# A change to a kernel

A Trainium2 kernel in Tile. Each change is traced through the code before it is run; then its result is given, and at the end why.

## The inputs

From the reference program:

~~~python
D_MODEL = 1024
BATCH = 1
SEQ = 1024
DEPTH = 2
GRID_W = 64
CTX_LEN = 256
N_EVEN = (DEPTH + 1) // 2
N_ODD = DEPTH // 2
D_FF = -(-8 * D_MODEL // (3 * 256)) * 256
RMS_EPS = 1e-6
FOURIER_CH = D_MODEL // 2
FOURIER_GROUPS = 4
FOURIER_GDIM = FOURIER_CH // FOURIER_GROUPS
HY_CH = D_MODEL - FOURIER_CH
HY_ORDER = 2
HY_SHORT = 3
HY_BANDS = 16
HY_EMB = 1 + 2 * HY_BANDS
HY_FILTER_HID = 64
HY_FAST_DECAY = 0.3
HY_SLOW_DECAY = 1.5
HY_DECAY_TARGET = 1e-2
AB_IN = FOURIER_CH + (HY_ORDER + 1) * HY_CH
NA_HEADS = 16
NA_HEAD_DIM = D_MODEL // NA_HEADS
NA_KH_MAX = 8
NA_KW = 16
NA_QCOLS = NA_KW
NA_KCOLS = 2 * NA_KW
kernel_name = "hybrid_fnet_hyena_natten_dit"
_drawn_inputs = setup_inputs
def setup_inputs(seed: int = 0) -> dict:
    key = jax.random.key(seed)
    ks = jax.random.split(key, 26)
    D = D_MODEL
    def nrm(k, shape, s):
        return jax.random.normal(k, shape, jnp.float32) * s
    return {
        "x": nrm(ks[0], (BATCH, SEQ, D), 1.0),
        "c": nrm(ks[1], (BATCH, D), 1.0),
        "ctx": nrm(ks[2], (BATCH, CTX_LEN, D), 1.0),
        "c_ctx": nrm(ks[3], (D,), 1.0),
        "ada_w": nrm(ks[4], (DEPTH, D, 6 * D), 0.5 * D ** -0.5),
        "ada_b": nrm(ks[5], (DEPTH, 6 * D), 0.02),
        "norm1_g": 1.0 + nrm(ks[6], (DEPTH, D), 0.02),
        "norm2_g": 1.0 + nrm(ks[7], (DEPTH, D), 0.02),
        "ffn_w_gate": nrm(ks[8], (DEPTH, D, D_FF), D ** -0.5),
        "ffn_w_up": nrm(ks[9], (DEPTH, D, D_FF), D ** -0.5),
        "ffn_w_down": nrm(ks[10], (DEPTH, D_FF, D), D_FF ** -0.5),
        "ab_w_in": nrm(ks[11], (N_EVEN, D, AB_IN), D ** -0.5),
        "ab_w_out": nrm(ks[12], (N_EVEN, FOURIER_CH + HY_CH, D), D ** -0.5),
        "hy_conv_w": nrm(ks[13], (N_EVEN, HY_SHORT, (HY_ORDER + 1) * HY_CH), HY_SHORT ** -0.5),
        "hy_conv_b": nrm(ks[14], (N_EVEN, (HY_ORDER + 1) * HY_CH), 0.02),
        "hy_f_w1": nrm(ks[15], (N_EVEN, HY_EMB, HY_FILTER_HID), HY_EMB ** -0.5),
        "hy_f_b1": nrm(ks[16], (N_EVEN, HY_FILTER_HID), 0.02),
        "hy_f_freq": 1.0 + nrm(ks[17], (N_EVEN, HY_FILTER_HID), 0.02),
        "hy_f_w2": nrm(ks[18], (N_EVEN, HY_FILTER_HID, HY_FILTER_HID), HY_FILTER_HID ** -0.5),
        "hy_f_b2": nrm(ks[19], (N_EVEN, HY_FILTER_HID), 0.02),
        "hy_f_w3": nrm(ks[20], (N_EVEN, HY_FILTER_HID, 2 * HY_ORDER * HY_CH), HY_FILTER_HID ** -0.5),
        "hy_bias": nrm(ks[21], (N_EVEN, HY_ORDER, HY_CH), 0.5),
        "na_w_qkv": nrm(ks[22], (N_ODD, D, 3 * D), D ** -0.5),
        "na_w_out": nrm(ks[23], (N_ODD, D, D), D ** -0.5),
        "na_rpb": nrm(ks[24], (N_ODD, NA_HEADS, 2 * NA_KH_MAX - 1, 2 * NA_KW - 1), 0.1),
        "final_g": 1.0 + nrm(ks[25], (D,), 0.02),
    }
def setup_inputs(seed=0):
    import zlib
    import numpy as np
    out = dict(_drawn_inputs(seed))
    spreads = {}
    factors = {'norm1_g': 8.0,
     'norm2_g': 6.653,
     'hy_conv_b': 8.0,
     'hy_f_w1': 3.333,
     'hy_f_b1': 8.0,
     'hy_f_freq': 8.0,
     'hy_f_w2': 2.947,
     'hy_f_b2': 8.0,
     'hy_f_w3': 3.165,
     'na_rpb': 8.0,
     'final_g': 2.813}
    for name, (base, spread) in spreads.items():
        noise = np.random.default_rng([zlib.crc32(name.encode()), seed]).standard_normal(out[name].shape)
        drawn = base * np.exp(spread * noise) if base else spread * noise
        out[name] = __import__('jax').numpy.asarray(drawn.astype(out[name].dtype))
    for name, factor in factors.items():
        out[name] = (out[name] * factor).astype(out[name].dtype)
    return out
~~~

## The kernel

This version passes the check below. Parts that the changes do not touch are left out, as marked.

~~~python
import math
from contextlib import ExitStack, nullcontext
import numpy as np
import concourse.bass as bass
import concourse.tile as tile
from concourse import mybir
from concourse.masks import make_identity
F32 = mybir.dt.float32
F32R = mybir.dt.float32r
F16 = mybir.dt.float16
BF16 = mybir.dt.bfloat16
AF = mybir.ActivationFunctionType
ALU = mybir.AluOpType
AX = mybir.AxisListType.X
MUL, ADD, SUB, MAX, MIN = ALU.mult, ALU.add, ALU.subtract, ALU.max, ALU.min
P = 128
D = 1024
KB = D // P
LAT = 1024
# ... lines 20 to 22 left out
NEG = -1.0e30
# ... lines 24 to 26 left out
OFF = {0: 0, 1: 512, 3: 512, 4: 768}
KSTART = (0, 8, 24, 32)
# ... lines 29 to 47 left out
def _blk(m):
    kk, n = m.shape
    return m.reshape(kk // P, P, n).transpose(1, 0, 2)
def hyena_consts(L):
    f = np.float32
    H = L // 2
# ... lines 54 to 92 left out
        for j, part in enumerate(_parts16(m)):
# ... lines 94 to 97 left out
def fourier_consts(L):
    H = L // 2
# ... lines 100 to 116 left out
    _, c, s, _ = fourier_consts(LAT)
    fc = np.zeros((2, 4, 2, P, 512), np.float32)
    for i, m in enumerate((c, s)):
        for j, part in enumerate(_hilo(m)):
            fc[i, :, j] = part.reshape(4, P, 512)
    out["fc_l"] = fc
    _, c, s, _ = fourier_consts(CTX)
# ... lines 124 to 162 left out
class Builder:
# ... lines 164 to 188 left out
    def S4(self, dt=F32, w=1024):
        return self.p4.tile([P, w], dt, tag="s4", name=self.nm("s4"))
    def S2(self, dt=F32, w=512):
        return self.p2.tile([P, w], dt, tag="s2", name=self.nm("s2"))
    def G(self, dt=F32, w=512):
        return self.pg.tile([P, w], dt, tag="g", name=self.nm("g"))
# ... lines 195 to 201 left out
    def PS(self):
        self.pk = (self.pk + 1) % self.banks
        return self.PQ() if self.pk >= 6 else self.pp.tile([P, 512], F32, tag="ps", name=self.nm("ps"))
    def PP(self):
        return self.pp.tile([P, 512], F32, tag="ps", name=self.nm("ps"))
# ... lines 207 to 216 left out
    def ldr(self, out, in_):
        self.last_ldr = self.nc.gpsimd.dma_start(out, in_).ins
    def tap(self, name, ap):
        if self.taps is not None and name in self.taps:
# ... lines 221 to 223 left out
    def mm(self, o, l, r, st, sp):
        self.nc.tensor.matmul(o, l, r, start=st, stop=sp)
    def split(self, src, hi, lo, pool=False):
        nc = self.nc
        self.last_hi = nc.scalar.copy(hi, src).ins
        eng = nc.gpsimd if pool else nc.vector
        self.last_lo = eng.tensor_tensor(lo, src, hi.bitcast(F32), SUB).ins
# ... lines 231 to 268 left out
        acc = {pc: self.PS() for pc in pcs}
# ... lines 270 to 279 left out
        for pc in (0, 1):
# ... lines 281 to 333 left out
        ps = self.PP()
# ... lines 335 to 408 left out
        if pc not in self.sq:
# ... lines 410 to 413 left out
    def rms_begin(self, pc, accs=None, c0=0):
# ... lines 415 to 417 left out
        ps = self.PS() if self.banks == 8 else self.PQ()
# ... lines 419 to 427 left out
    def rms_end(self, pc, c, copy=True):
# ... lines 429 to 433 left out
        ps = self.PS() if self.banks == 8 else self.PQ()
# ... lines 435 to 462 left out
        for pc, r in zip(pcs, self.rms(pcs)):
# ... lines 464 to 494 left out
        for sq, c0, cw in (("l", 0, 512), ("c", 512, 128)):
# ... lines 496 to 545 left out
    def filter_sum(self, sq, o, raw):
        nc = self.nc
        nb = 4 if sq == "l" else 1
        if sq == "l":
            acc = self.S4()
            for b in range(nb):
                t, x = acc if b == 0 else self.S4(), self.S4()
# ... lines 553 to 567 left out
        ps = self.PS()
# ... lines 569 to 577 left out
    def filter_spectrum(self, sq, o, raw):
# ... lines 579 to 587 left out
        nc.scalar.copy(fh[0][0:1, :], re[0:1, :])
        nc.vector.tensor_tensor(fh[1][0:1, :], re[0:1, :], fh[0][0:1, :].bitcast(F32), SUB)
        m0, m1 = self.mask[:, 0:1], self.mask[:, 1:2]
        fpi = self.PS()
        alt, one = self.alt[:, 2:4], self.alt[0:1, 0:2]
        fr0 = self.S2()
        def operands():
            for i in range(4):
                for b in range(nb):
# ... lines 597 to 607 left out
                    self.split(t, xh, xl)
                    yield xh, xl, self.cmat(2 * nb * P, a["ff_" + sq][i, b])
            yield None
        ops = operands()
        nxt = next(ops)
        for i in (0, 1, 2, 3):
            cls, eo = i % 2, i // 2
            accs = [self.PS() for _ in range(nb)]
            for b in range(nb):
# ... lines 617 to 621 left out
                nxt = next(ops)
# ... lines 623 to 636 left out
            for fb in range(nb):
# ... lines 638 to 641 left out
                nc.scalar.copy(t, accs[fb])
# ... lines 643 to 647 left out
        for _ in tot:
            pass
    def short_conv(self, acc, hb, inv):
# ... lines 651 to 656 left out
        for pc in (0, 1, 2):
# ... lines 658 to 660 left out
            nc.scalar.activation(t[:, :w], acc[pc][:, :w], AF.Identity, scale=w1, bias=bb)
# ... lines 662 to 666 left out
    def in_proj(self, u, fill):
# ... lines 668 to 676 left out
        sums, cols = self.sums_of, self.wcol
        staged, scales, ready = {}, {}, {}
        def stage(k):
            if k < 16:
                staged[k] = self.S4()
# ... lines 682 to 698 left out
        for k, nb in enumerate(order):
# ... lines 700 to 708 left out
            if nb < 4:
                self.p01 = [self.S2(), self.S2()]
                for pc in PCS:
                    t = self.S2(F32, 256) if pc == 2 else self.p01[pc]
                    w = WID[pc]
                    nc.scalar.mul(t[:, :w], acc[pc][:, :w], inv)
# ... lines 715 to 727 left out
            else:
                cb = hb - 8
                t = self.S4()
# ... lines 731 to 737 left out
    def hy_forward(self, sq, o):
        nc, a = self.nc, self.a
        PS, T = (self.PS, self.T) if sq == "l" else (self.PQ, self.T)
        nb = 4 if sq == "l" else 1
        H = nb * P
        ab = self.ab[sq]
        tr = {}
        for b in range(nb):
            for s in (0, 1):
                ps = PS()
# ... lines 748 to 751 left out
                self.split(ps, hi, lo)
# ... lines 753 to 755 left out
        for cls in (0, 1):
            for fb in range(nb):
                spec = []
                for i, s in ((cls, cls), (2 + cls, 1 - cls)):
                    mt = self.cmat(2 * H, a["vf_" + sq][i, fb], None, False)
                    mh, ml = mt[:, :H], mt[:, H:]
                    ps = PS()
                    for b in range(nb):
                        sl = slice(b * P, (b + 1) * P)
# ... lines 765 to 768 left out
                    spec.append(ps)
# ... lines 770 to 778 left out
                for kind, (x0, x1, op) in enumerate((((c, fr), (s, g), SUB), ((c, g), (s, fr2), ADD))):
# ... lines 780 to 783 left out
                    if nb == 4:
                        key = (kind, cls, fb // 2)
                        if key not in Y:
                            Y[key] = (self.S4(F32R), self.S4(F32R))
# ... lines 788 to 791 left out
                    self.split(t0, hi, lo)
                yield
    def hy_inverse(self, sq, o, y):
        nc, a = self.nc, self.a
        PS, T = (self.PS, self.T) if sq == "l" else (self.PQ, self.T)
        nb = 4 if sq == "l" else 1
        H = nb * P
# ... lines 799 to 802 left out
        for h in range(H // hw):
            if sq == "l":
                acc = [PS() for _ in range(4)]
            else:
                acc = [t[:, j:j + 256] for t in (PS(), PS()) for j in (0, 256)]
            mats = [(part, fi, i, fb) for part, fams in ((0, (0, 3)), (1, (1, 2))) for fi, i in enumerate(fams)
                    for fb in range(0, nb, 2)]
            ms = {}
            def product(part, fi, i, fb, cb):
                kind, cls = (0, i) if i < 2 else (1, i - 2)
                cs = slice(cb * P, (cb + 1) * P)
                for f in range(fb, min(fb + 2, nb)):
                    m = ms[(i, fb)][:, (f % 2) * 512:(f % 2) * 512 + 512]
                    if nb == 4:
                        yh, yl = (q[:, (f % 2) * 512:(f % 2) * 512 + 512][:, cs] for q in Y[(kind, cls, f // 2)])
                        first, last = fi == 0 and f == 0, fi == 1 and f == nb - 1
                        sl = slice(part * 256, part * 256 + 256)
                    else:
                        yh, yl = (q[:, cs] for q in Y[(kind, cls, 0)])
                        first, last = fi == 0 and part == 0, fi == 1 and part == 1
                        sl = slice(0, 256)
                    self.mm(acc[cb][:, sl], yh, m[:, 0:256], first, False)
                    self.mm(acc[cb][:, sl], yh, m[:, 256:512], False, False)
                    self.mm(acc[cb][:, sl], yl, m[:, 0:256], False, last)
            for part, fi, i, fb in mats:
                ms[(i, fb)] = self.cmat(min(nb, 2) * 512, a["vi_" + sq][h, i, :, fb:fb + min(nb, 2)],
                                        lambda t: t.rearrange("p (f c) -> p f c", c=512), False, True)
                if sq == "l":
                    for cb in range(4):
                        product(part, fi, i, fb, cb)
# ... lines 833 to 838 left out
            for cb in range(4):
# ... lines 840 to 860 left out
                else:
                    b = 4 + cb
                    for src, st, rev in ((v[:, :hw], n0, False), (v[:, hw:2 * hw], m0, True)):
# ... lines 864 to 870 left out
                        self.split(src, hi, lo)
                if sq == "c" and cb % 2:
                    yield
    def folded(self, p0, p1, H, q, qn, po_eng):
        nc = self.nc
        pe, po, pm = self.T(), self.T(), self.T(F32, 129)
        rv = p1[:, 1:H][:, ::-1]
        nc.vector.tensor_tensor(pe[:, 1:H], p0[:, 1:H], rv, ADD)
        nc.vector.tensor_tensor(pe[:, 0:1], p0[:, 0:1], p1[:, 0:1], ADD)
        po_eng.tensor_tensor(po[:, 1:H], p0[:, 1:H], rv, SUB)
# ... lines 881 to 884 left out
        nc.vector.tensor_reduce(q, pv[:, 0], axis=AX, op=ADD)
        nc.vector.tensor_reduce(qn, pv[:, 1], axis=AX, op=ADD)
        prs = []
        for src, w in ((pe, H), (po, H), (pm, P)):
            hi, lo = self.S2(F32R, w), self.S2(F32R, w)
            self.split(src[:, :w], hi, lo)
            prs.append((hi, lo))
        return prs
    def channels(self, prs, cg, nb, PS):
        outs = []
        for src, off, nbk in ((prs[0], 0, nb), (prs[1], 128, nb), (prs[2], 0, 1)):
            dh, dl = self.S2(F32R, nbk * P), self.S2(F32R, nbk * P)
            for b0 in range(0, nbk, 2):
                bs = range(b0, min(b0 + 2, nbk))
                ps = PS()
                for b in bs:
                    o = ps[:, (b - b0) * 256:(b - b0) * 256 + 256]
                    sl = slice(b * P, (b + 1) * P)
# ... lines 903 to 908 left out
                self.split(v, dv[0], dv[1])
            outs.append((dh, dl))
        return outs
    def fourier_load(self, sq):
        cg = self.S2(F32R)
        self.ldr(cg[:, :256], self.a["cg_" + sq][0])
        self.ldr(cg[:, 256:], self.a["cg_" + sq][1])
# ... lines 916 to 918 left out
    def middle(self, cgf, q, qn, mid, PS):
        nc = self.nc
        nc.vector.tensor_tensor(q, q, qn, SUB)
        ps = PS()
        self.mm(ps[:, 0:4], cgf, q, True, True)
        nc.vector.tensor_copy(mid, ps[:, 0:4])
    def fourier_front(self):
# ... lines 926 to 929 left out
        for g in range(4):
            new = self.folded(*self.p01, 512, q[:, g:g + 1], qn[:, g:g + 1], self.nc.gpsimd)
            yield
            if prs is not None:
# ... lines 934 to 936 left out
        self.middle(cgf, q, qn, self.mid, self.PS)
    def fourier_send(self, prs, cg, g):
        c = 0
        for parts in self.channels(prs, cg, 4, self.PS):
            for t in parts:
                w = t.shape[1]
                self.ldr(self.fd[g][:, c:c + w], t.bitcast(F32))
                c += w
        yield
    def fourier_out(self, oe, oo, raw, H, T):
# ... lines 947 to 949 left out
        nc.scalar.copy(so[:, :H], oo)
# ... lines 951 to 958 left out
    def fourier_l(self, y):
        nc, a = self.nc, self.a
        mats, ops = {}, {}
        def load_ops(g):
# ... lines 963 to 965 left out
            ops[g] = (t[0:2], t[2:4], (t[4][:, :P], t[4][:, P:]))
        load_ops(0)
        yield
        for i in (0, 1):
            for b in range(4):
                m = self.S4(F32R)
                self.ldr(m[:, :512], a["fc_l"][i, b, 0])
                self.ldr(m[:, 512:], a["fc_l"][i, b, 1])
# ... lines 974 to 976 left out
        for g in range(4):
            ae, ao, am = ops.pop(g)
            ye, yo = self.PS(), self.PS()
            for b in range(4):
                sl = slice(b * P, (b + 1) * P)
                m = mats[(0, b)]
                if b == 0:
                    for j, (xh, xl) in ((0, (ae[0][:, sl], ae[1][:, sl])), (1, am)):
                        c0 = slice(j * 256, j * 256 + 256)
                        c1 = slice(512 + j * 256, 512 + j * 256 + 256)
                        self.mm(ye[:, c0], xh, m[:, c0], j == 0, False)
                        self.mm(ye[:, c0], xl, m[:, c0], False, False)
                        self.mm(ye[:, c0], xh, m[:, c1], False, False)
# ... lines 990 to 999 left out
            raw = self.S4()
# ... lines 1001 to 1003 left out
            for pc in (0, 1):
                self.split(raw[:, 512 * pc:512 * pc + 512], y.ap(0, g, pc), y.ap(1, g, pc))
            yield
    def fourier_c(self, y):
# ... lines 1008 to 1010 left out
        for i in range(3):
            m = self.S2(F32R)
            self.ldr(m[:, :256], a["fc_c"][i, 0])
            self.ldr(m[:, 256:], a["fc_c"][i, 1])
            mats[i] = m
        raws = []
        for g in range(4):
# ... lines 1018 to 1030 left out
            raws.append(raw)
            yield
        self.middle(cgf, q, qn, mid, self.PQ)
        for g in range(4):
            nc.vector.tensor_copy(raws[g][:, P:P + 1], mid[:, g:g + 1])
            self.split(raws[g][:, :256], y.ap(0, g, 2), y.ap(1, g, 2))
    def out_proj(self, wname, y, groups, h, l, m, after, fill):
# ... lines 1038 to 1040 left out
        def fetch():
            if todo:
                ready.append(self.weights(a[wname][todo.pop(0)]))
# ... lines 1044 to 1056 left out
    def pair(self, key):
        if self.spare is None:
            t = self.S4(F16, 2048)
# ... lines 1060 to 1069 left out
    def operand_scale(self, l, m, conds):
# ... lines 1071 to 1075 left out
        for c in conds:
            for k in (0, 1):
                j = 2 * c + k
                sl = slice((m + k) * 8, (m + k) * 8 + 8)
                nc.vector.tensor_reduce(v[:, j:j + 1], self.ada[(l, c)][:, sl], axis=AX, op=MAX,
# ... lines 1081 to 1097 left out
    def qkv_sums(self):
        a = self.a
        self.qs = self.C(44)
# ... lines 1101 to 1104 left out
        for j, k in enumerate((32, 33, 34, 35, *range(32), *range(36, 44))):
            t = self.S4()
            self.ldr(t, src[k])
            self.abs_sums([t], self.qs[:, k:k + 1])
# ... lines 1109 to 1111 left out
    def first_scales(self, l):
        keys = [(l, i, m) for i in range(l + 1) for m in (0, 1)]
        n, k = len(keys), 3 * len(self.wsc)
        q = self.qs[:, 32 + 4 * l:36 + 8 * l]
        s, inv = self.scale_cols(q, self.wcol, k, n)
        for j, key in enumerate(keys):
            self.wsc[key] = (s[:, j:j + 1], inv[:, j:j + 1])
    def qkv_scales(self):
        nc = self.nc
        bounds = self.over_partitions(self.qs[:, :32].rearrange("p (i k) -> p i k", k=1))
        t = self.C(8)
        nc.vector.tensor_reduce(t[:, :4], bounds.rearrange("p (i k) -> p i k", k=8), axis=AX, op=MAX)
# ... lines 1124 to 1131 left out
        self.qinv, self.oinv = c[:, 0:1], c[:, 1:2]
    def over_partitions(self, sums):
# ... lines 1134 to 1136 left out
        with self.nc.allow_low_precision(reason="a bound, within a factor of two"):
            self.nc.vector.tensor_reduce(sb, sums, axis=AX, op=ADD)
        ps = self.PS()
# ... lines 1140 to 1145 left out
    def scale_cols(self, sums, cols, k, n=1):
        nc = self.nc
        ps = self.over_partitions(sums.rearrange("p (i k) -> p i k", i=n))
# ... lines 1149 to 1153 left out
    def wino_first(self, h, l, m, r):
        nc = self.nc
        self.X, self.raw, self.spare = {}, {}, None
        for j in range(4):
            for b in (j, j + 4):
# ... lines 1159 to 1162 left out
                nc.scalar.activation(hi, t, AF.Identity, bias=sh)
# ... lines 1164 to 1166 left out
    def wino_second(self, h, l, m, r):
# ... lines 1168 to 1171 left out
        def out(key, j, src):
            hi, lo = self.pair((key, j))
            nc.scalar.copy(hi, src)
# ... lines 1175 to 1180 left out
        for j in range(4):
# ... lines 1182 to 1185 left out
            ts.append([t11, t12, None, t21])
# ... lines 1187 to 1205 left out
        for j in range(4):
# ... lines 1207 to 1209 left out
            nc.scalar.activation(hi, t22, AF.Identity, bias=sh)
# ... lines 1211 to 1217 left out
    def wino_weights(self, key, done=None, half=None):
# ... lines 1219 to 1223 left out
        if half is not None:
            for x in src:
                for c in (0, 512):
                    st.append(half())
                    self.ld(st[-1], x[:, c:c + 512])
            a11, a12, a21, a22 = st
        else:
            st = [self.pw.tile([P, 1024], F32, tag="ws", name=self.nm("ws")), self.S4()]
# ... lines 1232 to 1238 left out
        w = self.first_row(st[0], scale) if done is None else done
# ... lines 1240 to 1254 left out
        op("S4", s4)
        yield w
    def wino_steps(self, w, tile, ctile=None):
        nc = self.nc
        def prod(ps, a, b, first):
            for j in range(4):
                (wh, wl), (xh, xl) = w[a], self.X[(b, j)]
                sl = slice(j * P, (j + 1) * P)
                for x, y in ((wh, xh), (wh, xl), (wl, xh)):
                    nc.tensor.matmul(ps, x[:, sl], y, start=first and j == 0 and x is wh and y is xh,
                                     stop=j == 3 and x is wl, skip_group_check=True)
        def snap(ps, tile=tile):
            t = tile()
            nc.scalar.copy(t, ps)
            return t
        pa = self.PS()
# ... lines 1271 to 1273 left out
        pc = self.PS()
# ... lines 1275 to 1277 left out
        pb = self.PS()
# ... lines 1279 to 1289 left out
        prod(pb, "S4", "B22", False)
# ... lines 1291 to 1300 left out
    def ffn(self, l, u, h, hs, second, after, keep=None, begun={}):
# ... lines 1302 to 1304 left out
        sops = [{k: self.DR([P, 512]) for k in ("S1", "S2", "S3", "S4")} for _ in range(n2)]
        hidc = [self.DR([P, 2, 256]) for _ in range(n2 if u is not None else 0)]
        nh = n2 - 2
        sums_of = self.sums_of
        def sums(i):
# ... lines 1310 to 1321 left out
            for k, x in (("S1", a22), ("S2", a11), ("S3", a21), ("S4", a12)):
                self.ldr(sops[i][k], x)
# ... lines 1324 to 1326 left out
        if u is not None:
            for fb in range(NFB):
# ... lines 1329 to 1337 left out
                self.ldr(hidc[fb // 2][:, fb % 2], t[:, :256])
# ... lines 1339 to 1344 left out
        def finish(i, gate):
# ... lines 1346 to 1357 left out
            for k, t in zip(BOPS, (b11, b21, t2, t1, b12, b22, t4)):
                self.ldr(bops[i][k], t)
        prev = None
        waiting = {}
        def fetch(i, m):
            b = begun.get((i, m))
            if i < n2 and (b is None or not b.whole):
# ... lines 1365 to 1368 left out
        for i in range(n2):
            g, up = begun.get((i, 0)), begun.get((i, 1))
            if g is None or not g.whole:
# ... lines 1372 to 1375 left out
            if g is None:
                g = Steps(self.wino_steps(w, self.G))
                g.to(1)
            if prev is not None:
# ... lines 1380 to 1383 left out
            if up is None:
# ... lines 1385 to 1405 left out
            t = self.G()
# ... lines 1407 to 1418 left out
    def down_scales(self, l, n):
        nc = self.nc
        dc = self.C(8)
        big, sw, sh, both, inv = dc[:, 0:2], dc[:, 2:3], dc[:, 3:4], dc[:, 4:5], dc[:, 5:6]
        bounds = self.over_partitions(self.sums_of.rearrange("p (i k) -> p i k", k=4))
        nc.vector.tensor_reduce(big[:, 0:1], bounds[:, :n], axis=AX, op=MAX)
        nc.vector.tensor_reduce(big[:, 1:2], bounds[:, n:], axis=AX, op=MAX)
        nc.vector.tensor_scalar(big, big, 1e-30, None, op0=MAX)
        nc.vector.reciprocal(dc[:, 2:4], big)
        nc.vector.tensor_tensor(both, sw, sh, MUL)
# ... lines 1429 to 1431 left out
        return sw, sh, both, gcol
    def down(self, l, scales, bops, sops, hidc, hs, h, todo, after, keep):
# ... lines 1434 to 1437 left out
        sw, sh, both, gcol = scales
        def operands(asrc, bsrc, last):
            f = self.S4()
# ... lines 1441 to 1443 left out
            if last:
                hi, lo = self.S4(F32R), self.S4(F32R)
                nc.scalar.activation(hi[:, :512], fa, AF.Copy, scale=both)
                nc.scalar.copy(hi[:, 512:], fb)
                nc.vector.scalar_tensor_tensor(lo[:, :512], fa, both, hi[:, :512].bitcast(F32), op0=MUL, op1=SUB)
                nc.vector.tensor_tensor(lo[:, 512:], fb, hi[:, 512:].bitcast(F32), SUB)
            else:
                t = self.S4(F16, 2048)
# ... lines 1452 to 1455 left out
        def prods(acc, ops, j, c0, c1, first, last):
            hi, lo = ops
            sl = slice(j * P, (j + 1) * P)
            xs = slice(512 + c0, 512 + c1)
            for k, (x, y) in enumerate(((hi, hi), (hi, lo), (lo, hi))):
                m = nc.tensor.matmul(acc[j][:, c0:c1], x[:, sl], y[:, xs], start=first and k == 0, stop=last and k == 2,
                                     skip_group_check=True)
            return m.ins
        def load_h(nbs, pc):
            for nb in nbs:
                if pc < 2 or nb % 2 == 0:
                    t = self.S2()
                    if pc < 2:
                        self.ldr(t, hs[nb][:, pc * 512:pc * 512 + 512])
                        h.put(0, nb, pc, t)
                    else:
                        for k in (0, 1):
                            self.ldr(t[:, k * 256:k * 256 + 256], hs[nb + k][:, 1024:])
                            h.put(0, nb + k, 2, t[:, k * 256:k * 256 + 256])
        def evict(acc, r, j, pc, final):
            nb = 4 * r + j
            n = WID[pc]
            c0 = OFF[pc] % 512 if pc > 2 else 0
            t = h.ap(0, nb, pc)
            nc.vector.scalar_tensor_tensor(t, acc[j][:, c0:c0 + n], gcol[:, nb:nb + 1], t, op0=MUL, op1=ADD)
# ... lines 1481 to 1484 left out
            elif final and j < 3:
                x = self.TK()
                nc.scalar.activation(x[:, :n], t, AF.Square)
                sq = self.sq[1][0][:, c0:c0 + n]
# ... lines 1489 to 1491 left out
        seq = (("A11", "B11", 0, 1, False), ("A12", "B21", 0, 1, True), ("S2", "T2", 0, 0, False), ("S1", "T1", 1, 0, False),
               ("S3", "T3", 1, 0, True), ("S4", "B22", 0, 0, True), ("A22", "T4", 1, 1, True))
# ... lines 1494 to 1498 left out
        for p, (ak, bk, r, pc, final) in enumerate(seq):
            acc = sets[p % 2]
            late = []
            for i in range(n2):
# ... lines 1503 to 1512 left out
                ops = operands(src, bops[i][bk], i >= n2 - 2)
                if p == 6 and i >= n2 - (4 if l else 3):
                    late.append((i, ops))
                else:
                    with self.follow(end):
                        for j in range(4):
                            m = prods(acc, ops, j, 0, 512, p in (0, 1, 3) and i == 0, i == n2 - 1)
# ... lines 1520 to 1522 left out
            for q in (3, 4) if l == 1 and p == 6 else (pc,):
                for j in range(4):
                    c0 = OFF.get(q, 0) % 512 if q > 2 else 0
                    for i, ops in late:
                        prods(acc, ops, j, c0, c0 + WID[q], False, i == n2 - 1)
# ... lines 1528 to 1535 left out
        if l == 0:
# ... lines 1537 to 1540 left out
            for kb in range(NFB):
# ... lines 1542 to 1546 left out
                with self.follow(self.last_ldr):
                    self.ldr(f, hidc[kb // 2][:, kb % 2])
                self.split(f, t[:, :256], t[:, 256:])
                f = self.pw.tile([P, 1024], F32, tag="ws", name=self.nm("ws")) if kb % 3 < 2 else self.S4()
                wh, wl = self.pair1()
                self.ld(f.rearrange("p (r k) -> p r k", r=2), w[kb].rearrange("r p k -> p r k"))
                self.split(f, wh, wl)
# ... lines 1554 to 1568 left out
    def halves_ahead(self):
        self.halves = {}
        self.first_scales(1)
        for b in range(KB):
            for n in ("wk", "wq"):
                st, t = self.S4(), self.S4(F16, 2048)
# ... lines 1575 to 1577 left out
                self.ldr(d, t)
                yield
        for b in range(KB):
            st, t = self.S4(), self.S4(F16, 2048)
# ... lines 1582 to 1584 left out
            self.ldr(d, t)
            yield
        nc = self.nc
        for i in (0, 1):
            for m in (0, 1):
                key = (1, i, m)
                st = [self.S4(), self.S4()]
# ... lines 1592 to 1596 left out
                t = self.S4(F16, 2048)
                self.half_split(st[0], scale, t[:, :1024], t[:, 1024:])
                self.ldr(d[0], t)
                def op(k, x):
                    t = self.S2(F16, 1024)
                    self.half_split(x, scale, t[:, :512], t[:, 512:])
                    self.ldr(d[1 + k, :, :1024], t)
# ... lines 1604 to 1622 left out
    def weights_ahead(self, key, w):
        for k, n in enumerate(("S2", "S1", "S3", "A22", "S4")):
# ... lines 1625 to 1627 left out
        for _ in range(3):
# ... lines 1629 to 1634 left out
    def values(self, u):
# ... lines 1636 to 1638 left out
        for tbs in ((0, 1, 2, 3), (4, 5, 6, 7, 8, 9)):
            for ch in range(2):
                acc = {tb: self.PS() for tb in tbs}
# ... lines 1642 to 1653 left out
                    yield
                for tb in tbs:
                    t = self.T()
                    nc.scalar.copy(t, acc[tb])
                    nc.vector.tensor_reduce(mx[:, ch * 10 + tb:ch * 10 + tb + 1], t, axis=AX, op=MAX,
                                            apply_absolute_value=True)
                    self.ld(self.vd[tb * P:(tb + 1) * P, ch * 512:(ch + 1) * 512], t)
        m1, m2 = self.C(1), self.C(1)
        self.vs, self.vsi = self.C(1), self.C(1)
        nc.vector.tensor_reduce(m1, mx, axis=AX, op=MAX)
        nc.gpsimd.partition_all_reduce(m2, m1, channels=P, reduce_op=bass.bass_isa.ReduceOp.max)
        nc.vector.tensor_scalar(m2, m2, 1e-30, None, op0=MAX)
        nc.vector.reciprocal(m1, m2)
        nc.vector.tensor_scalar(self.vs, m1, 8192.0, None, op0=MUL)
        nc.vector.tensor_scalar(self.vsi, m2, 1.0 / 8192.0, self.oinv, op0=MUL, op1=MUL)
        self.g2col = self.C(8)
# ... lines 1670 to 1676 stand in the diff
            acc[pc] = self.PQ()
            for kb in range(KB):
                for w, part in ((wh, 0), (wh, 1), (wl, 0)):
                    self.mm(acc[pc][:, :WID[pc]], w[:, kb * P:(kb + 1) * P], view(u.ap(part, kb, pc)),
                            kb == 0 and w is wh and part == 0, kb == KB - 1 and w is wl)
                yield WID[pc] / 1024
        def by_chunk(x):
            return x.rearrange("p (r h c) -> p h r c", r=8, h=4)
        def value(c):
            st = self.T()
            w = 512 if c < 4 else 256
            if c < 4:
                src = self.vd[0:LAT].rearrange("(g r w) c -> r w g c", g=4, r=4)
                for r in range(4):
                    self.ld(st[r * 32:r * 32 + 32].rearrange("p (g c) -> p g c", g=4),
                            src[r, KSTART[c]:KSTART[c] + 32, :, pr * P:(pr + 1) * P])
            else:
                self.ld(st[:, :w].rearrange("p (j c) -> p j c", j=2),
                        self.vd[LAT:LAT + CTX, pr * P:(pr + 1) * P].rearrange("(j p) c -> p j c", j=2))
            n = w // 64
            t = self.S4(F16, 2048) if c < 4 else self.S2(F16, 1024)
            v = t[:, :66 * n].rearrange("p (k c) -> p k c", c=66)
            lo = t[:, 66 * n:130 * n]
            src = st[:, :w].rearrange("p (k c) -> p k c", c=64)
            nc.gpsimd.memset(v[:, :, 64:65], 1.0)
            nc.scalar.activation(v[:, :, :64], src, AF.Copy, scale=self.vs)
            nc.vector.scalar_tensor_tensor(lo.rearrange("p (k c) -> p k c", c=64), src, self.vs, v[:, :, :64],
                                           op0=MUL, op1=SUB)
            vt.append((v, lo))
        if pr == 0:
            self.aw = self.halves_of("wk", 0)
        acc = {}
        wk = self.aw
        for pc in (0, 1, 2):
            for i, s in enumerate(lin(*wk, pc, acc)):
                if i == 3:
                    value(len(vt))
                if pc == 1 and i == 6:
# ... lines 1715 to 1730 stand in the diff
                if i == 3:
                    value(len(vt))
# ... lines 1733 to 1757 stand in the diff
        self.banks = 6
        n = sum(self.attn_prep(0, u))
        prep = (x for pr in range(1, 9) for x in (self.attn_prep(pr, u) if pr < 8 else fill))
        load = (x for pr in range(8) for x in self.attn_load(pr))
        items, done = [], 0
        ahead = 1
        for k in range(64 + ahead):
            it = next(load, None)
            if it is not None:
                items.append(it)
            for stage in range(3):
                i = k - ahead - stage
                if 0 <= i < 64:
                    next(items[i], None)
                while done < (k * 3 + stage + 5) * n / 24:
                    done += next(prep)
        for it in items[-2:]:
            for _ in it:
                pass
# ... lines 1777 to 1816 stand in the diff
            nc.gpsimd.tensor_tensor(lies[:, 512:], pc, lies[:, :512], SUB)
            nc.sync.dma_start_transpose(t.rearrange("p (j q) -> p j q", q=P), lies)
            pts[0] = t
        for k, src, n in ((1, bias[0], 3), (0, pc, 4), (2, bias[1], 3)):
            if k == 0 and turned:
                continue
            ps = self.PS()
            for j in range(n):
                nc.tensor.transpose(ps[:, j * P:(j + 1) * P], src[:, j * P:(j + 1) * P], self.ident)
            t = self.S2(F16, 1024)
            w = n * P
            nc.scalar.copy(t[:, :w], ps[:, :w])
            nc.vector.tensor_tensor(t[:, 512:512 + w], ps[:, :w], t[:, :w], SUB)
            pts[k] = t
        yield
        o = self.PS()
# ... lines 1833 to 1845 stand in the diff
                v, vl = vt[cv][0][:, k, :65], vt[cv][1][:, k * 64:k * 64 + 64]
                self.mm(oo, ph, v, n == 0, False)
                self.mm(oo[:, :64], ph, vl, False, False)
# ... lines 1849 to 1858 stand in the diff
        ps = self.PS()
        for c in range(4):
            nc.tensor.transpose(ps[:, c * P:(c + 1) * P], osb[:, c * P:(c + 1) * P], self.ident)
        t = self.TK(F16, 1024)
        nc.scalar.copy(t[:, :512], ps)
        nc.vector.tensor_tensor(t[:, 512:], ps, t[:, :512], SUB)
        self.ldr(self.od[pr][hf], t)
    def load_x(self, pc):
        a = self.a
        if pc == 2:
            tiles = []
            for i in range(4):
                t = self.S2()
                self.ld(t, a["ctx_t"][i])
                tiles += [t[:, :256], t[:, 256:]]
            return tiles
        tiles = []
        for b in range(KB):
            t = self.S2()
            self.ld(t, a["x_t"][b][:, pc * 512:pc * 512 + 512])
            tiles.append(t)
        return tiles
    def run(self):
# ... lines 1882 to 1894 left out
        def norms():
            rows = []
            for i in (8, 9, 0, 1, 2, 3, 4, 5, 6, 7):
                rows.append((i, self.S4()))
                self.ld(rows[-1][1], a["x_row"][i])
            yield
            sq = self.C(10)
            with self.follow(self.last_hi):
                for i, t in rows:
                    nc.scalar.activation(t, t, AF.Square, accum_out=sq[:, i:i + 1])
            nc.scalar.activation(sq, sq, AF.Sqrt, scale=1.0 / D, bias=self.eps)
            nc.vector.reciprocal(sq, sq)
            yield
            for pc in PCS:
                w = WID[pc]
                t = self.T()
                for j in range(w // P):
                    i = OFF.get(pc, LAT) // P + j
                    nc.scalar.mul(t[:, j * P:(j + 1) * P], self.ident, sq[:, i:i + 1])
                ps = self.PS()
                self.mm(ps[:, :w], self.ones, t[:, :w], True, True)
                rs[pc] = self.S2()
                nc.scalar.copy(rs[pc][:, :w], ps[:, :w])
# ... lines 1918 to 1950 left out
        for _ in range(4):
# ... lines 1952 to 1954 left out
        for i, _ in enumerate(fr):
# ... lines 1956 to 1961 left out
        for i, _ in enumerate(self.filter_spectrum("l", 0, raws["l"][0])):
# ... lines 1963 to 1976 left out
        for _ in filt:
# ... lines 1978 to 1999 left out
        for i, _ in enumerate(self.hy_inverse("l", 1, y)):
# ... lines 2001 to 2019 left out
        def spill(h, hs, pcs):
            for pc in pcs:
                for b in range(KB):
                    self.ldr(hs[b][:, pc * 512:pc * 512 + WID[pc]], h.ap(0, b, pc))
        rest = []
        def after1(pcs):
# ... lines 2026 to 2036 left out
            else:
                rest.append(self.rms((1,))[0])
# ... lines 2039 to 2043 left out
        hd = [self.DR([P, LAT]) for _ in range(KB)]
# ... lines 2045 to 2056 left out
        self.ffn(0, uf, h3, hs0, (x for r in rest for x in self.wino_second(h, 0, 3, r)), after2, hd)
# ... lines 2058 to 2061 left out
        for i, _ in enumerate(self.values(u1)):
# ... lines 2063 to 2068 left out
        def load_o(b, pcs, load=None):
            if 0 in pcs:
                ot[b] = self.S4(F16, 2048)
            for pc in pcs:
                t = ot[b][:, pc * 1024:pc * 1024 + 1024]
                (load or self.ldr)(t, self.od[b][pc])
                for part in (0, 1):
                    o.put(part, b, pc, t[:, part * 512:part * 512 + 512])
# ... lines 2077 to 2079 left out
        def load_h2(nb, pc):
            t = self.S2()
            self.ldr(t, hd[nb][:, pc * 512:pc * 512 + 512])
# ... lines 2083 to 2085 left out
        def first_part(pc):
            for nb in range(KB):
                wh, wl = (self.pw.tile([P, 1024], F16, tag=g, name=self.nm(g)) for g in ("wh", "wl"))
                for k, x in enumerate((wh, wl)):
                    (self.ld if pc else self.ldr)(x[:, :768], self.halves[("w_out2", nb)][:, k * 1024:k * 1024 + 768])
                acc = self.PQ() if pc == 0 else self.PS()
                for kb in range(6):
# ... lines 2093 to 2099 left out
                    for w, part in ((wh, 0), (wh, 1), (wl, 0)):
                        self.mm(acc, w[:, kb * P:(kb + 1) * P], by_row(o.ap(part, kb, pc)),
                                kb == 0 and w is wh and part == 0, kb == 5 and w is wl)
# ... lines 2103 to 2120 left out
        for i, _ in enumerate(first_part(1)):
            if i == 2:
                c = self.rms_begin(0)
            if i == 5:
                first = self.wino_first(h2, 1, 3, self.rms_end(0, c))
            if i > 5 and i % 3 == 1:
                next(first, None)
        last_part(1)
        spill(h2, hs1, (1,))
        def scale_out(pc, r):
            w = WID[pc]
            n = 512 // w
            for b0 in range(0, KB, n):
                t = self.G()
# ... lines 2135 to 2138 left out
                (self.ldr if pc == 0 or b0 % 4 else self.ld)(
# ... lines 2140 to 2143 left out
        def after4(pc):
# ... lines 2145 to 2149 left out
            c0 = (pc - 3) * 256
            sq = self.TK()
            nc.scalar.activation(sq[:, c0:c0 + 256], h4.ap(0, KB - 1, pc), AF.Square)
            yield from scale_out(pc, self.rms_end(pc, self.rms_begin(pc, [self.sq[1][0], sq], c0), False))
        begun = {(0, 0): self.wino_begin(1, 0, 0, self.G)}
# ... lines 2155 to 2157 left out
        begun[(1, 0)] = self.wino_begin(1, 1, 0, self.G, self.TK)
        begun[(1, 1)] = self.wino_begin(1, 1, 1, self.TK, self.S2)
        self.ffn(1, None, h4, hs1, self.wino_second(h2, 1, 3, r1), after4, begun=begun)
def host_layout(i):
# ... lines 2162 to 2169 left out
    o["cond"] = np.stack([f["c"].reshape(KB, P), f["c_ctx"].reshape(KB, P)], axis=1).transpose(2, 0, 1).reshape(P, 16)
# ... lines 2171 to 2193 left out
    o["mlpv"] = np.stack([np.tile(f[k][0], 2) for k in ("hy_f_b1", "hy_f_b2", "hy_f_freq")], axis=1)
    o["w3"] = np.concatenate([f["hy_f_w3"][0]] * 2, axis=0)
    cw = np.concatenate([f["hy_conv_w"][0], f["hy_conv_b"]], axis=0)
# ... lines 2197 to 2199 left out
    bias = np.full((16, 2, 4, P, 384), NEG, np.float32)
    for hf in range(2):
        for r in range(8):
            row = 8 * hf + r
            rs = min(max(row - 4, 0), 8)
            for c in range(4):
                for w in range(16):
                    qc = 16 * c + w
                    ws = min(max(qc - 8, 0), 48)
                    for kr in range(rs, rs + 8):
                        c0 = (kr - 4 * hf) * 32 + ws - KSTART[c]
                        dc = ws - qc + 15
                        bias[:, hf, c, r * 16 + w, c0:c0 + 16] = rpb[:, kr - row + 7, dc:dc + 16]
    o["bias"] = bias
# ... lines 2214 to 2231 left out
~~~

## The check

Each version is built for the chip and then run in the instruction-level simulator with its race detector on. The run must end, and the outputs must be finite and agree with the reference within bounds. A version can fail by a data race, a semaphore race, a deadlock, NaN or inf, wrong values, a read of memory that it has not written, or a refusal by the build. The simulator fills memory that was never written with NaN and refuses most reads of bytes that still belong to an earlier tile. Tile gives a tile its slot at its first write; tiles of one tag take their slots in the order in which the code first writes them, while other ready work may be reordered; a deadlock over slots is found when the kernel is built.

## Change 1, to the kernel above

~~~diff
--- before.py
+++ after.py
@@ -1670,7 +1670,7 @@
         nc.vector.tensor_scalar(self.g2col, self.ada[(1, 0)][:, 16:24], self.vsi, None, op0=MUL)
     def attn_prep(self, pr, u):
         nc, a = self.nc, self.a
-        kk = [self.S4(F32R), self.S4(F32R)]
+        kh, kl = self.S4(F32R), self.S4(F32R)
         kc = self.S2(F32R)
         qs, vt = {}, []
         def lin(wh, wl, pc, acc, view=lambda x: x):
@@ -1715,16 +1715,12 @@
                     wq = self.halves_of("wq", pr)
                 yield s
             w = WID[pc]
-            for hd in (0, 1):
-                own, other = slice(hd * 64, hd * 64 + 64), slice(64 - hd * 64, 128 - hd * 64)
-                dst = kk[hd][:, pc * 512:pc * 512 + w] if pc < 2 else kc[:, hd * 256:hd * 256 + 256]
-                if pc < 2:
-                    nc.scalar.copy(dst[own], acc[pc][own, :w])
-                    nc.vector.tensor_tensor(dst[other], acc[pc][own, :w], dst[own].bitcast(F32), SUB)
-                else:
-                    nc.scalar.mul(dst[own], acc[pc][own, :w], -1.0)
-                    nc.vector.scalar_tensor_tensor(dst[other], acc[pc][own, :w], -1.0, dst[own].bitcast(F32),
-                                                   op0=MUL, op1=SUB)
+            if pc < 2:
+                self.split(acc[pc], *(t[:, pc * 512:pc * 512 + w] for t in (kh, kl)))
+            else:
+                nc.scalar.mul(kc[:, :w], acc[pc][:, :w], -1.0)
+                nc.vector.scalar_tensor_tensor(kc[:, w:], acc[pc][:, :w], -1.0, kc[:, :w].bitcast(F32),
+                                               op0=MUL, op1=SUB)
         nxt = None
         for pc in (0, 1):
             for i, s in enumerate(lin(*wq, pc, acc, by_chunk)):
@@ -1733,25 +1729,19 @@
                 if pc == 1 and i == 3 and pr < 7:
                     nxt = self.halves_of("wk", pr + 1)
                 yield s
-            for hd in (0, 1):
-                own, other = slice(hd * 64, hd * 64 + 64), slice(64 - hd * 64, 128 - hd * 64)
-                qh, ql = self.S2(F32R), self.S2(F32R)
-                nc.scalar.mul(qh[own], acc[pc][own], self.qinv[own])
-                nc.vector.scalar_tensor_tensor(ql[own], acc[pc][own], self.qinv[own], qh[own].bitcast(F32), op0=MUL, op1=SUB)
-                for t in (qh, ql):
-                    self.ldr(t[other].bitcast(F32), t[own].bitcast(F32))
-                qs[(hd, pc)] = (qh, ql)
+            qh, ql = self.S2(F32R), self.S2(F32R)
+            nc.scalar.mul(qh, acc[pc], self.qinv)
+            nc.vector.scalar_tensor_tensor(ql, acc[pc], self.qinv, qh.bitcast(F32), op0=MUL, op1=SUB)
+            qs[pc] = (qh, ql)
         self.aw = nxt
-        self.prep[pr] = (qs, kk, kc, vt)
+        self.prep[pr] = (qs, (kh, kl), (kc[:, :256], kc[:, 256:]), vt)
         yield 0.1
     def attn_load(self, pr):
         qs, kk, kc, vt = self.prep[pr]
         for hf in (0, 1):
             osb = {}
-            for hd in (0, 1):
-                for c0 in (0, 2):
-                    yield self.attn_item(pr * 2 + hd, hd, hf, c0, qs[(hd, hf)], kk[hd], kc[:, hd * 256:hd * 256 + 256], vt,
-                                         osb, pr if hd == 1 and c0 == 2 else None)
+            for c in range(4):
+                yield self.attn_item(pr, hf, c, qs[hf], kk, kc, vt, osb)
     def attention(self, u, fill):
         self.prep = {}
         self.od = [[self.DR([P, LAT], F16) for _ in range(2)] for _ in range(8)]
@@ -1777,40 +1767,34 @@
         self.banks = 8
         for _ in prep:
             pass
-    def attn_item(self, head, hd, hf, c0, qs, kk, kc, vt, osb, out):
+    def attn_item(self, pr, hf, c, qs, kk, kc, vt, osb):
         nc, a = self.nc, self.a
-        rlo = 4 * hf
-        bias, loc = [], []
-        pctx = self.PS()
-        for i in (0, 1):
-            c = c0 + i
+        bias = []
+        for hd in (0, 1):
             b = self.G(F32, 384)
-            self.ldr(b, a["bias"][head, hf, c])
+            self.ldr(b, a["bias"][pr * 2 + hd, hf, c])
             bias.append(b)
-            q = [t[:, c * P:(c + 1) * P] for t in qs]
-            for part in (0, 1):
-                self.mm(pctx[:, i * 256:i * 256 + 256], q[part], kc, part == 0, part == 1)
-        for i in (0, 1):
-            c = c0 + i
-            q = [t[:, c * P:(c + 1) * P] for t in qs]
-            ps = self.PS()
-            for part in (0, 1):
-                kv = kk.rearrange("p (r w) -> p r w", w=64)[:, rlo:rlo + 12, KSTART[c]:KSTART[c] + 32]
-                self.mm(ps[:, :384], q[part], kv, part == 0, part == 1)
-            loc.append(ps)
+        pctx, loc = ([self.PS(), self.PS()] for _ in range(2))
+        qc = [t[:, c * P:(c + 1) * P] for t in qs]
+        kw = [t.rearrange("p (r w) -> p r w", w=64)[:, 4 * hf:4 * hf + 12, KSTART[c]:KSTART[c] + 32] for t in kk]
+        for acc, keys, w in ((pctx, kc, 256), (loc, kw, 384)):
+            for x, y in ((0, 0), (0, 1), (1, 0)):
+                for hd in (0, 1):
+                    r = slice(hd * 64, hd * 64 + 64)
+                    self.mm(acc[hd][:, :w], qc[x][r], keys[y][r], x == 0 and y == 0, x == 1)
         yield
         st = self.pt.tile([P, 16], F32, tag="st", name=self.nm("st"))
         cm, mx, rv = (st[:, 2 * i:2 * i + 2] for i in range(3))
-        nc.vector.tensor_reduce(cm, pctx.rearrange("p (i k) -> p i k", i=2), axis=AX, op=MIN)
         pc = self.T()
         for i in (0, 1):
+            nc.vector.tensor_reduce(cm[:, i:i + 1], pctx[i][:, :256], axis=AX, op=MIN)
             nc.vector.tensor_tensor_reduce(bias[i], loc[i][:, :384], bias[i], -1.0, cm[:, i:i + 1], ADD, MIN,
                                            mx[:, i:i + 1])
-            nc.scalar.activation(pc[:, i * 256:i * 256 + 256], pctx[:, i * 256:i * 256 + 256], AF.Exp,
+            nc.scalar.activation(pc[:, i * 256:i * 256 + 256], pctx[i][:, :256], AF.Exp,
                                  bias=mx[:, i:i + 1], scale=-1.0)
             nc.scalar.activation(bias[i], bias[i], AF.Exp, bias=mx[:, i:i + 1], scale=-1.0)
         pts = [None] * 3
-        turned = 8 * (head // 2) + 4 * hf + 2 * hd + c0 // 2 < 52
+        turned = 8 * pr + 4 * hf + c < 52
         if turned:
             lies, t = self.S2(F16, 1024), self.S2(F16, 1024)
             nc.scalar.copy(lies[:, :512], pc)
@@ -1833,13 +1817,12 @@
         if hf not in osb:
             osb[hf] = self.S2()
         for i in (0, 1):
-            c = c0 + i
             ops = []
             for g in range(3):
                 gg = hf + g
-                ops.append((pts[1 + i], g, c, 2 * gg + hd))
+                ops.append((pts[1 + i], g, c, 2 * gg + i))
             for j in range(2):
-                ops.append((pts[0], 2 * i + j, 4, 2 * j + hd))
+                ops.append((pts[0], 2 * i + j, 4, 2 * j + i))
             oo = o[:, i * 65:(i + 1) * 65]
             for n, (t, j, cv, k) in enumerate(ops):
                 ph, pl = t[:, j * P:(j + 1) * P], t[:, 512 + j * P:512 + (j + 1) * P]
@@ -1849,10 +1832,10 @@
                 self.mm(oo, pl, v, False, n == 4)
         both = o[:, :130].rearrange("p (i c) -> p i c", c=65)
         nc.vector.reciprocal(rv, both[:, :, 64])
-        nc.vector.tensor_tensor(osb[hf][:, c0 * P:c0 * P + 256].rearrange("p (i q) -> p i q", i=2)[:, :, hd * 64:hd * 64 + 64],
-                                both[:, :, :64], rv.unsqueeze(2).to_broadcast([P, 2, 64]), MUL)
-        if out is not None:
-            self.attn_out(out, hf, osb[hf])
+        nc.vector.tensor_tensor(osb[hf][:, c * P:(c + 1) * P].rearrange("p (i d) -> p i d", i=2), both[:, :, :64],
+                                rv.unsqueeze(2).to_broadcast([P, 2, 64]), MUL)
+        if c == 3:
+            self.attn_out(pr, hf, osb[hf])
         yield
     def attn_out(self, pr, hf, osb):
         nc = self.nc
~~~

### Trace

1. Hunks in order.
- Hunk 1: `kk` (two "s4" tiles, one per head) becomes `kh, kl` (hi and lo, both heads); still two "s4" tiles.
- Hunk 2: K eviction uses `self.split` over 128 partitions; `kc[:, :256]` holds negated hi, `kc[:, 256:]` negated lo.
- Hunk 3: Q eviction makes two "s2" tiles per `pc` instead of four; the `ldr` partition copies go; `qs` is keyed by `pc`; `attn_load` yields one item per chunk `c`, holding both heads.
- Hunk 4: `attn_item` loads bias per head, takes four `PS()` tiles instead of three, issues 64-row matmuls, reduces `cm` per head, and recomputes `turned`.
- Hunk 5: value index `2 * gg + i`, `2 * j + i`.
- Hunk 6: `osb` columns `c * P` onward; `attn_out` at `c == 3`.

2. K eviction. For `pc` 0 and 1, `w` is 512 and `acc[pc]` is `[P, 512]`, so `kh[:, 0:512]` and `kh[:, 512:1024]` are written on all partitions, likewise `kl`. `split` defaults to `pool=False`, so the PSUM read is on ScalarE then VectorE, with one PSUM input in the subtraction. For `pc` 2, `dst` was 256 wide against `acc[pc][own, :w]`, so `w` is 256; `kc[:, :256]` and `kc[:, 256:]` cover the 512 columns. ScalarE and VectorE share the `acc` bank, but the VectorE instruction reads what ScalarE wrote, which orders them. The SBUF input and output now start at partition 0, so no two SBUF inputs start in different quadrants.

3. Q eviction. `self.qinv` is `c[:, 0:1]`; the earlier code read `qinv[own]` for both halves, so all 128 partitions are written. `qh` and `ql` are written whole by engines before any matmul reads them. The removed `ldr` copies carried waits on their own sources and destinations. `by_chunk` is unchanged, so chunk `c` of half `hf` is columns `c * 128` to `c * 128 + 128` of `qs[hf]`.

4. Score arithmetic. Head `hd` occupies partitions `hd * 64` to `hd * 64 + 63` of both projections, as `own` showed. The pairs `(0, 0), (0, 1), (1, 0)` give qh·kh + qh·kl + ql·kh. Only ql·kl is dropped, the same three-term form as `lin`. Start is at `(0, 0)`, stop at `x == 1`, the last pair. Shapes: `qc[x][r]` is [64, 128], `kc[y][r]` is [64, 256], `kw[y][r]` is [64, 12, 32] = 384 columns. For `hf` 1, `c` 3, rows 4 to 15 and columns 32 to 63 lie within the 16 × 64 view. Both operands start at partition 0 or both at 64, which satisfies the tile-position rule in the Trainium skill, "TensorE: Matmul & The Clock Gate".

5. Do two row tiles write one bank? The Trainium skill, "PSUM — Partial Sum Buffer", warns that TensorE writes from different row tiles into one bank collide. Head 0 is row tile 0 and head 1 is row tile 64, issued alternately. The line `pctx, loc = ([self.PS(), self.PS()] for _ in range(2))` yields four distinct one-bank tiles, and `acc[hd]` gives each head its own. All four are live together until the softmax stage, so they sit in four banks. Each bank holds one accumulation group, so no start flag clears another group's bits. A bank reused later by another tile waits for the release that follows the VectorE and ScalarE readers.

6. PSUM slots. With `banks = 6`, `pk` stays below 6 and every `PS()` is tag "ps"; `pk >= 6` going to `PQ` implies six slots. The stage loop with `ahead = 1` runs, on trip k, stage 0 of item k−1, stage 1 of item k−2, stage 2 of item k−3. Stage 0 of item k−1 therefore writes its four tiles before stage 1 of item k−2 is traced, and that stage is the one reading item k−2's four. That is eight tiles against six slots (before: three plus three).

7. Following the first writes of tag "ps".
- k=1: item 0 writes `pctx[0], pctx[1], loc[0], loc[1]`: four slots.
- k=2: item 1's `pctx` pair fills slots five and six; its `loc[0]` must wait for a release. Item 0's stage 1 releases its four through `tensor_reduce`, `tensor_tensor_reduce` and `activation`. These need item 0's matmuls, its bias, `st` and `pc = self.T()`; none is a later "ps" write. Tile orders first writes of one tag and may run other ready work early, so those readers can be scheduled ahead of item 1's `loc` matmuls. Two slots go to item 1's `loc`, two remain for item 0's transposes of `bias[0]` and `bias[1]`, each freed by its `copy` and subtraction.
- Middle trip: item i+1 holds four, item i's transposes use two, then `o` of item i−1 and the `attn_out` tile follow. Their readers need "s2", `TK` and `osb` tiles, not later "ps" tiles. Item i+2's writes come next and wait on item i+1's stage 1 readers, which again precede any "ps" need.
- Unturned items, index 52 to 63: three transposes cycle through two free slots, each freed by its own readers.
No cycle forms within "ps".

8. A cycle through another tag? Stage 1 of item 0 first writes `pc` (tag of `T`), which by order follows `st = self.T()` of `value` calls traced earlier in prep; those depend on `vd` loads and "s4"/"s2" slots. "s2" demand drops from eight to four Q tiles per pair, "s4" and "g" demand is unchanged (two bias tiles per item). Prep matmuls use `PQ`, not "ps". The pool sizes and the body of `fill` are left out.

9. Item count and pacing. 8 × 2 × 4 = 64 items, matching `range(64 + ahead)`. `8 * pr + 4 * hf + c` runs 0 to 63, the same sequence index as the old formula. The yields in `attn_prep` are unchanged, so `self.prep[pr]` is ready at the same trips.

10. Softmax and values. `i` is now the head: `bias[i]`, `loc[i]`, `pctx[i]`, `cm[:, i]` agree. `pctx[i][:, :256]` is exactly the written part. `pts[1 + i]` is `bias[i]` transposed; `pts[0]` blocks `2 * i + j` are head i's context probabilities. In `value`, `k` is group × 2 + head, so `vt[c]` index `2 * gg + i` peaks at 2·3+1 = 7 of 8, and `vt[4]` index at 3 of 4.

11. Output. `osb[hf][:, c * P:(c + 1) * P]` as (i, 64) puts head i at column `c * 128 + i * 64`, the old position of chunk `c`, head `hd`. Chunks 0 to 3 fill 512 columns, and `attn_out` is traced after the write at `c == 3`.

12. Weighing. Values, coverage and operand legality close. The riskiest new access is the alternating row-tile matmul into PSUM, closed by `pctx, loc = ([self.PS(), self.PS()] for _ in range(2))`. The remaining risk is a slot deadlock from eight wanted tiles over six, which step 7 resolves by releases needing no later "ps" write. The forecast is a pass, with deadlock the likeliest alternative.

Verdict before the run: it passes the check (chance of passing: 66 in 100).

### Result

The version passed the check. It also gave the right result on a Trainium2 chip.

## Why change 1 passed

A near version failed with a data race:

~~~text
PsumBankConflict: PSUM bank conflict (core 0): PE WRITE(ps_3848_17793) and the earlier PE WRITE(ps_3848_17793) both use PSUM bank 3, partitions 0-31, and nothing orders them: the earlier instruction is PE instruction #13466 and engine PE is only synchronized with PE instructions through #13395. PSUM collision: two Tensor Engine matmuls from different row tiles (stationary operands at SBUF partitions 0 and 64, tiling mode 64x128) write the same PSUM bank quadrant (partitions 0-127 and 0-127) without ordering. The PE array runs different row tiles of one tiling mode concurrently; on trn2 this is NRT error 1004 (PSUM_COLLISION) at 4 or more fp32 columns per matmul and silently wrong sums at 1-2 [cut]
~~~

From that version to this one (the hunks that bear on the fault; one other is left out):

~~~diff
--- before.py
+++ after.py
@@ -1776,28 +1775,21 @@
             self.ldr(b, a["bias"][pr * 2 + hd, hf, c])
             bias.append(b)
-        pctx = self.PS()
-        loc = [self.PS(), self.PS()]
-        q = [t[:, c * P:(c + 1) * P] for t in qs]
-        def score(hd, local, x, y):
-            r = rows[hd]
-            if local:
-                o = loc[hd][:, :384]
-                k = kk[y][r].rearrange("p (r w) -> p r w", w=64)[:, 4 * hf:4 * hf + 12, KSTART[c]:KSTART[c] + 32]
-            else:
-                o, k = pctx[:, hd * 256:hd * 256 + 256], kc[y][r]
-            self.mm(o, q[x][r], k, x == 0 and y == 0, x == 1)
-        for first in (0, 1):
+        pctx, loc = ([self.PS(), self.PS()] for _ in range(2))
+        qc = [t[:, c * P:(c + 1) * P] for t in qs]
+        kw = [t.rearrange("p (r w) -> p r w", w=64)[:, 4 * hf:4 * hf + 12, KSTART[c]:KSTART[c] + 32] for t in kk]
+        for acc, keys, w in ((pctx, kc, 256), (loc, kw, 384)):
             for x, y in ((0, 0), (0, 1), (1, 0)):
                 for hd in (0, 1):
-                    score(hd, hd != first, x, y)
+                    r = slice(hd * 64, hd * 64 + 64)
+                    self.mm(acc[hd][:, :w], qc[x][r], keys[y][r], x == 0 and y == 0, x == 1)
         yield
         st = self.pt.tile([P, 16], F32, tag="st", name=self.nm("st"))
         cm, mx, rv = (st[:, 2 * i:2 * i + 2] for i in range(3))
-        nc.vector.tensor_reduce(cm, pctx.rearrange("p (i k) -> p i k", i=2), axis=AX, op=MIN)
         pc = self.T()
         for i in (0, 1):
+            nc.vector.tensor_reduce(cm[:, i:i + 1], pctx[i][:, :256], axis=AX, op=MIN)
             nc.vector.tensor_tensor_reduce(bias[i], loc[i][:, :384], bias[i], -1.0, cm[:, i:i + 1], ADD, MIN,
                                            mx[:, i:i + 1])
-            nc.scalar.activation(pc[:, i * 256:i * 256 + 256], pctx[:, i * 256:i * 256 + 256], AF.Exp,
+            nc.scalar.activation(pc[:, i * 256:i * 256 + 256], pctx[i][:, :256], AF.Exp,
                                  bias=mx[:, i:i + 1], scale=-1.0)
             nc.scalar.activation(bias[i], bias[i], AF.Exp, bias=mx[:, i:i + 1], scale=-1.0)
~~~

The change splits the score matmuls by head: `qc[x][r]` with `r = slice(hd * 64, hd * 64 + 64)` starts at partition 0 for one head and 64 for the other, and the innermost loop `for hd in (0, 1)` alternates them. These are two row tiles.

The deciding rule is in the Trainium skill, "PSUM — Partial Sum Buffer": different row tiles must not write one PSUM bank at the same time, and software has to keep them apart. The message states the same.

The line that holds it is `pctx, loc = ([self.PS(), self.PS()] for _ in range(2))`. With `acc[hd][:, :w]`, each head writes its own tile, and four live tiles occupy four banks.

The near version had one `pctx = self.PS()` and wrote `pctx[:, hd * 256:hd * 256 + 256]`. Its message names one tile, `ps_3848_17793`, on both sides, with stationary operands at partitions 0 and 64. That is likely `pctx`, since each `loc[hd]` took one head. Staggering through `score(hd, hd != first, x, y)` still left head 1's first `pctx` matmul three after head 0's last, with only two `loc` matmuls between them and no wait.

The original kernel also shared one `pctx`, but its `q[part]` and `kc` spanned all 128 partitions, so no second row tile existed.

The trace in hindsight. Step 5 decided it, by the real cause: one bank for each row tile.

The pass settles the doubt of steps 6 to 8: eight "ps" tiles over six slots gave no deadlock when the kernel was built. Those steps rested on left-out lines: six slots were inferred from `pk >= 6`, and the pool sizes, `PQ`, `T` and `fill` are not printed. Step 2's width of 256 and step 3's full write of `qinv` were inferred from earlier reads, as `WID` and the writer of `c` are left out. The right result on the chip supports both and step 4's three-term product.

To carry over. When a change cuts a matmul's contraction into partition ranges that start at different partitions, such as 0 and 64, check that each range writes its own PSUM tile. Disjoint columns of a one-bank tile still share the bank, and issue order on TensorE does not separate row tiles of one tiling mode.
